# A change to a kernel

A Trainium2 kernel in Tile. Each change is traced through the code before it is run; then its result is given, and at the end why.

## The inputs

From the reference program:

~~~python
D_MODEL = 2048
BATCH = 1
SEQ = 256
DEPTH = 1
SB_HEADS = 8
SB_HEAD_DIM = 128
SB_WIDTH = SB_HEADS * SB_HEAD_DIM
Q_BLOCK = 128
S5_WIDTH = 1024
S5_GROUP = 16
S5_GROUPS = S5_WIDTH // S5_GROUP
S5_STATE = 64
ML_HEADS = 4
ML_HEAD_DIM = 256
ML_WIDTH = ML_HEADS * ML_HEAD_DIM
ML_CHUNK = 64
ML_CONV = 4
N_GROUPS = 4
EXPERTS_PER_GROUP = 8
N_EXPERTS = N_GROUPS * EXPERTS_PER_GROUP
TOP_K = 2
EXPERT_FF = 256
EPS = 1e-6
IN_SIZES = (SB_WIDTH, SB_WIDTH, SB_WIDTH,
            S5_WIDTH,
            ML_WIDTH, ML_WIDTH, ML_WIDTH, ML_WIDTH,
            ML_HEADS, ML_HEADS,
            D_MODEL, D_MODEL, D_MODEL)
IN_COLS = sum(IN_SIZES)
kernel_name = "hybrid_sb_s5_mlstm_hmoe_adaln"
~~~

The reference program's inputs, by name, type and shape:

~~~text
x: float32 [1, 256, 2048]
c: float32 [1, 2048]
norm_mix_g: float32 [1, 2048]
norm_moe_g: float32 [1, 2048]
final_g: float32 [2048]
w_ada: float32 [1, 2048, 12288]
b_ada: float32 [1, 12288]
w_in: float32 [1, 2048, 14344]
ml_conv: float32 [1, 4, 2048]
ml_i_bias: float32 [1, 4]
ml_f_bias: float32 [1, 4]
s5_lam_re: float32 [1, 64, 64]
s5_lam_im: float32 [1, 64, 64]
s5_log_dt: float32 [1, 64]
s5_b_re: float32 [1, 64, 64, 16]
s5_b_im: float32 [1, 64, 64, 16]
s5_c_re: float32 [1, 64, 16, 64]
s5_c_im: float32 [1, 64, 16, 64]
s5_d: float32 [1, 1024]
s5_w_glu: float32 [1, 1024, 1024]
p_sb: float32 [1, 1024, 2048]
p_s5: float32 [1, 1024, 2048]
p_ml: float32 [1, 1024, 2048]
w_out: float32 [1, 2048, 2048]
moe_w_group: float32 [1, 2048, 4]
moe_b_group: float32 [1, 4]
moe_w_router: float32 [1, 2048, 32]
moe_b_router: float32 [1, 32]
moe_w1: float32 [1, 32, 2048, 256]
moe_w3: float32 [1, 32, 2048, 256]
moe_w2: float32 [1, 32, 256, 2048]
~~~

## The kernel

This version passes the check below. Parts that the changes do not touch are left out, as marked.

~~~python
import math
from contextlib import ExitStack
import numpy as np
import concourse.bass as bass
import concourse.tile as tile
from concourse import mybir
from concourse._compat import with_exitstack
F32 = mybir.dt.float32
F32R = mybir.dt.float32r
I32 = mybir.dt.int32
AF = mybir.ActivationFunctionType
ALU = mybir.AluOpType
AX = mybir.AxisListType
PSUM = bass.MemoryType.PSUM
P = 128
D = 2048
T = 256
W = 1024
NE = 32
FF = 256
# ... lines 21 to 36 left out
def kernel_body(ctx: ExitStack, tc: tile.TileContext, A, out, dbg=None):
# ... lines 38 to 43 left out
    ps = pool("ps", bufs=4, space=PSUM)
    def psum(tag, name):
        return ps.tile([P, 512], F32, tag=tag, name=name)
# ... lines 47 to 73 left out
    hT = [cp.tile([P, 16, T], F32R, tag=f"H{i}", name=f"hT{i}") for i in range(2)]
    def load_raw(src_ap, shape, name, rp=None, bufs=None):
        raw = (rp or st).tile([P, 2048], F32, tag="raw", bufs=bufs, name=name)
# ... lines 77 to 86 left out
    def split(src, shape, name):
        hi = st.tile([P, 1024], F32R, tag="hi", name=name + "h")
        lo = st.tile([P, 1024], F32R, tag="lo", name=name + "l")
        names = "abc"[:len(shape)]
        kw = {names[i]: shape[i] for i in range(len(shape))}
        hv, lv = hi, lo
        if len(shape) > 1:
            pat = f"p ({' '.join(names)}) -> p {' '.join(names)}"
            hv, lv = hi.rearrange(pat, **kw), lo.rearrange(pat, **kw)
        nc.scalar.copy(out=hv, in_=src)
        nc.vector.tensor_tensor(out=lv, in0=src, in1=hv.bitcast(F32), op=ALU.subtract)
        return hv, lv
    def wsplit(src_ap, name):
        raw = load_raw(src_ap, (4, 512), name)
        parts = [split(raw[:, 2 * h:2 * h + 2, :], (2, 512), f"{name}_{h}") for h in range(2)]
        return lambda kk: (parts[kk // 2][0][:, kk % 2], parts[kk // 2][1][:, kk % 2])
    def mm3(o, lhs, rhs, start, stop, **kw):
        nc.tensor.matmul(o, lhsT=lhs[0], rhs=rhs[0], start=start, stop=False, **kw)
        nc.tensor.matmul(o, lhsT=lhs[0], rhs=rhs[1], start=False, stop=False, **kw)
        nc.tensor.matmul(o, lhsT=lhs[1], rhs=rhs[0], start=False, stop=stop, **kw)
# ... lines 107 to 110 left out
    class ChanChunk:
        def __init__(self, name, src, nk, mov, tag, evac):
            self.name, self.src, self.nj, self.mov, self.tag, self.evac = name, src, nk // 4, mov, tag, evac
        def step(self, j):
# ... lines 115 to 118 left out
            for kk in range(4):
                wh, wl = w(kk)
# ... lines 121 to 133 left out
    class TokChunk:
        def __init__(self, name, src, nk, mov, tag, evac):
            self.name, self.src, self.nj, self.mov, self.tag, self.evac = name, src, nk // 4, mov, tag, evac
        def run(self):
            b = [psum(self.tag, f"{self.name}_b{i}") for i in range(2)]
            for j in range(self.nj):
                w = wsplit(self.src(j), f"{self.name}_w{j}")
                for kk in range(4):
                    wh, wl = w(kk)
# ... lines 143 to 154 left out
    def transpose(o, i, n):
        nc.tensor.transpose(o, i, ident[:n, :n])
    def scoped(name, **kw):
        es = ExitStack()
        return es, es.enter_context(tc.tile_pool(name=name, bufs=1, reuse_waits="tile", **kw))
# ... lines 160 to 163 left out
    modc = cp.tile([P, 6, 16], F32, name="modc")
    G1 = cp.tile([P, 16], F32, name="G1")
    def ada_cols(v, acc, ncols, kcols):
        pt = psum("ms", f"adac{v}_{kcols}")
        n = ncols // 128
        for q in range(n):
            blk, kk = divmod(q, 4)
# ... lines 171 to 174 left out
    def ada_first(v, j):
        acc = pbp.tile([P, 1024], F32, tag="acc", bufs=1, name=f"acc{v}_{j}")
        a = acc[:, :512]
        for jr in range(4):
            raw = load_raw(A["w_ada"][512 * jr:512 * jr + 512, v * D + 512 * j:v * D + 512 * j + 512]
# ... lines 180 to 187 left out
    def ada_rest():
        for v in (2, 3, 4, 5):
            for half in range(2):
                acc = pbp.tile([P, 1024], F32, tag="acc", bufs=1, name=f"accr{v}_{half}")
                for jr in range(4):
                    for kp in range(2):
                        c0 = v * D + 1024 * half
                        raw = load_raw(A["w_ada"][512 * jr:512 * jr + 512, c0:c0 + 1024]
# ... lines 196 to 211 left out
        for tt in range(2):
            junk = st.tile([P, D], F32, tag="raw", name=f"junk{tt}")
            nc.scalar.activation(junk, x_sb[:, tt, :], AF.Square, accum_out=ss[:, tt:tt + 1])
        nc.scalar.activation(rstd, ss, AF.Sqrt, bias=eps_t, scale=1.0 / D)
        nc.vector.reciprocal(rstd, rstd)
        for tt in range(2):
            nc.vector.tensor_scalar(x_sb[:, tt, :], x_sb[:, tt, :], rstd[:, tt:tt + 1], None, op0=ALU.mult)
    def hT_block(j):
        sl = slice(4 * j, 4 * j + 4)
# ... lines 221 to 223 left out
        for kp in range(2):
            pt = psum("ms", f"xT{j}_{kp}").rearrange("p (k t) -> p k t", k=2)
            for q in range(2):
                kk = 2 * kp + q
# ... lines 228 to 230 left out
            for q in range(2):
                kk = 2 * kp + q
                k = 4 * j + kk
                nc.scalar.activation(h[:, kk, :], pt[:, q, :], AF.Identity, bias=modc[:, 0, k:k + 1],
                                     scale=G1[:, k:k + 1])
        nc.scalar.copy(out=hT[0][:, sl, :], in_=h)
# ... lines 237 to 239 left out
    def s5_params():
# ... lines 241 to 254 left out
        V = nc.vector
        xr, xi = t32(), t32()
        V.tensor_tensor(out=v2(xr), in0=v2(lre), in1=dtb, op=ALU.mult)
        V.tensor_tensor(out=v2(xi), in0=v2(lim), in1=dtb, op=ALU.mult)
# ... lines 259 to 276 left out
        V.tensor_tensor(out=cm1, in0=sh, in1=sh, op=ALU.mult)
# ... lines 278 to 284 left out
        V.tensor_tensor(out=em, in0=em, in1=xc, op=ALU.mult)
        V.tensor_tensor(out=mk, in0=xc, in1=xr, op=ALU.is_equal)
        V.tensor_scalar(em2, er, 1.0, None, op0=ALU.subtract)
        V.tensor_tensor(out=em, in0=em, in1=em2, op=ALU.subtract)
        V.tensor_tensor(out=em, in0=em, in1=mk, op=ALU.mult)
        V.tensor_tensor(out=em, in0=em, in1=em2, op=ALU.add)
        nr, ni, lr = t32(), t32(), t32()
        V.tensor_tensor(out=nr, in0=em, in1=cm1, op=ALU.mult)
        V.tensor_tensor(out=nr, in0=nr, in1=em, op=ALU.add)
        V.tensor_tensor(out=nr, in0=nr, in1=cm1, op=ALU.add)
        V.tensor_tensor(out=ni, in0=er, in1=sn, op=ALU.mult)
        V.tensor_scalar(lr, cm1, 1.0, None, op0=ALU.add)
        V.tensor_tensor(out=lr, in0=lr, in1=er, op=ALU.mult)
        dn, t1, cr, ci = t32(), t32(), t32(), t32()
        V.tensor_tensor(out=dn, in0=lre, in1=lre, op=ALU.mult)
        V.tensor_tensor(out=t1, in0=lim, in1=lim, op=ALU.mult)
        V.tensor_tensor(out=dn, in0=dn, in1=t1, op=ALU.add)
        V.reciprocal(dn, dn)
        V.tensor_tensor(out=cr, in0=nr, in1=lre, op=ALU.mult)
        V.tensor_tensor(out=t1, in0=ni, in1=lim, op=ALU.mult)
        V.tensor_tensor(out=cr, in0=cr, in1=t1, op=ALU.add)
        V.tensor_tensor(out=cr, in0=cr, in1=dn, op=ALU.mult)
        V.tensor_tensor(out=ci, in0=ni, in1=lre, op=ALU.mult)
        V.tensor_tensor(out=t1, in0=nr, in1=lim, op=ALU.mult)
        V.tensor_tensor(out=ci, in0=ci, in1=t1, op=ALU.subtract)
        V.tensor_tensor(out=ci, in0=ci, in1=dn, op=ALU.mult)
        pt = psum("ms", "s5c")
# ... lines 312 to 319 left out
        V.tensor_copy(out=LI, in_=pt[:, 32:64])
        V.tensor_scalar(LIn, pt[:, 32:64], -1.0, None, op0=ALU.mult)
        V.tensor_copy(out=cf, in_=pt[:, 64:128].rearrange("p (r j) -> p r j", r=2))
# ... lines 323 to 352 left out
        for r, nm in enumerate(("s5_c_re", "s5_c_im")):
# ... lines 354 to 358 left out
            for u4 in range(2):
# ... lines 360 to 362 left out
                nc.scalar.copy(out=CT[:, 4 * u4:4 * u4 + 4, r, :], in_=pt)
# ... lines 364 to 367 left out
        pt = psum("ms", "stgT")
        transpose(pt[:, :72], stg, 72)
        tapd = cp.tile([P, 72], F32, name="tapd")
        V.tensor_copy(out=tapd, in_=pt[:, :72])
        s5["tap"] = tapd[:, :64].rearrange("p (w c) -> p w c", w=4)
        s5["d"] = tapd[:, 64:72]
    def ev_copy(dst, c0, scale=None):
        def f(i, b):
            o = dst[:, c0 + 2 * i:c0 + 2 * i + 2, :]
            if scale is None:
                nc.scalar.copy(out=o, in_=b)
            else:
                nc.scalar.activation(o, b, AF.Copy, scale=scale)
        return f
    def ev_conv(dst, c0, q0):
        def f(i, b):
            for m in range(2):
# ... lines 385 to 389 left out
                for s in range(1, 4):
                    nc.vector.scalar_tensor_tensor(o[:, s:], b[:, m, :T - s], tap[:, 3 - s, col:col + 1],
                                                   o[:, s:], op0=ALU.mult, op1=ALU.add)
            o2 = dst[:, 2 * i:2 * i + 2, :]
            nc.scalar.activation(o2, o2, AF.Silu)
        return f
    def ev_tok(dst):
        def f(tt, b):
            nc.scalar.copy(out=dst[:, tt, :], in_=b)
        return f
    TB = 128
    def s5_run():
# ... lines 402 to 405 left out
        V = nc.vector
        for tb in range(T // TB):
# ... lines 408 to 410 left out
            for r in range(2):
                for u4 in range(2):
                    bank = [psum("ms", f"bub{tb}_{r}_{u4}_{q}").rearrange("p (u t) -> p u t", u=4)
                            for q in range(4)]
                    for uu in range(4):
                        ut = 4 * u4 + uu
                        for q in range(4):
                            sl = slice(32 * q, 32 * q + 32)
                            nc.tensor.matmul(bank[q][:, uu, :], lhsT=BT[sl, ut, r, :],
                                             rhs=u_sb[sl, ut, t0:t0 + TB], start=True, stop=True)
                    for q in range(4):
                        nc.scalar.copy(out=buv[:, r, 4 * u4:4 * u4 + 4, q, :], in_=bank[q])
                    yield
            for t in range(TB):
                cur = bu[:, :, :, t]
# ... lines 426 to 434 left out
                V.tensor_tensor(out=pp, in0=pp, in1=qq, op=ALU.add)
                V.tensor_tensor(out=cur, in0=cur, in1=pp, op=ALU.add)
# ... lines 437 to 440 left out
            for u4 in range(2):
                pt = psum("ms", f"yc{tb}_{u4}").rearrange("p (u t) -> p u t", u=4)
                for uu in range(4):
                    ut = 4 * u4 + uu
                    for q in range(4):
                        sl = slice(32 * q, 32 * q + 32)
# ... lines 447 to 449 left out
                for uu in range(4):
                    ut = 4 * u4 + uu
                    o = u_sb[:, ut, t0:t0 + TB]
                    V.scalar_tensor_tensor(o, o, s5["d"][:, ut:ut + 1], pt[:, uu, :], op0=ALU.mult, op1=ALU.add)
# ... lines 454 to 457 left out
        nc.scalar.copy(out=ygs[0], in_=yg)
        V.tensor_tensor(out=ygs[1], in0=yg, in1=ygs[0].bitcast(F32), op=ALU.subtract)
        s5["ygs"] = ygs
        yield
    def glu_chunk(c4, ysp):
        def ev(i, b):
            sg = pbp.tile([P, 2, T], F32, tag="sgb", bufs=2, name=f"glu{c4}_{i}")
# ... lines 465 to 467 left out
            nc.scalar.copy(out=ysp[0][:, c:c + 2, :], in_=sg)
            nc.vector.tensor_tensor(out=ysp[1][:, c:c + 2, :], in0=sg, in1=ysp[0][:, c:c + 2, :].bitcast(F32),
                                    op=ALU.subtract)
        ChanChunk(f"glu{c4}", rows_kp(A["s5_w_glu"], 512 * c4), 8, s5["ygs"], "mm", ev).run()
    ml = {}
    p1 = None
    def gates_chunk():
# ... lines 475 to 479 left out
        wh = p1.tile([P, 16, 8], F32R, name="wifh")
        wl = p1.tile([P, 16, 8], F32R, name="wifl")
        nc.scalar.copy(out=wh, in_=wif)
        nc.vector.tensor_tensor(out=wl, in0=wif, in1=wh.bitcast(F32), op=ALU.subtract)
# ... lines 484 to 486 left out
        pt = psum("ms", "gif")
        for k in range(16):
            mm3(pt[:8, :T], (wh[:, k, :], wl[:, k, :]), (hT[0][:, k, :], hT[1][:, k, :]), k == 0, k == 15)
        g8 = p1.tile([8, T], F32, name="g8")
        nc.scalar.activation(g8, pt[:8, :T], AF.Identity, bias=bias8)
# ... lines 492 to 494 left out
        V = nc.vector
        e4 = p1.tile([4, T], F32, name="e4")
        nc.scalar.activation(e4, f4, AF.Abs)
        nc.scalar.activation(e4, e4, AF.Exp, scale=-1.0)
        nc.scalar.activation(e4, e4, AF.Ln, bias=ones[:4, 0:1])
        V.scalar_tensor_tensor(f4, f4, 0.0, e4, op0=ALU.min, op1=ALU.subtract)
        on4 = cp.tile([4, T], F32, name="on4")
        nc.gpsimd.memset(on4, 1.0)
        V.tensor_tensor_scan(e4, on4, f4, 0.0, op0=ALU.mult, op1=ALU.add)
        F4 = e4
        a4 = i4
        V.tensor_tensor(out=a4, in0=i4, in1=F4, op=ALU.subtract)
        M4 = p1.tile([4, T], F32, name="M4")
        V.tensor_tensor_scan(M4, on4, a4, 0.0, op0=ALU.mult, op1=ALU.max)
        em4 = F4
        V.tensor_tensor(out=em4, in0=F4, in1=M4, op=ALU.add)
        nc.scalar.activation(em4, em4, AF.Exp, scale=-1.0)
        pa = psum("ms", "aT")
# ... lines 513 to 515 left out
        V.tensor_copy(out=acol, in_=pa[:, :8].rearrange("p (s h) -> p s h", s=2))
        ml["M4"], ml["em4"], ml["acol"] = M4, em4, acol
    SEG = ((0, 0, 256), (256, 128, 256))
    def mlstm_den(den_ps, h, hh, S):
        for s in range(2):
            o, t0, t1 = SEG[s]
            nc.tensor.matmul(den_ps[:4, t0:t1], lhsT=colsel[:, h, :], rhs=S[:, o:o + t1 - t0],
                             start=(hh == 0 and s == 0), stop=(hh == 1 and s == 1), skip_group_check=True)
    def mlstm_scores(qt, kt, h, hh):
        V = nc.vector
        pm = psum("ms", f"Mb{h}")
        nc.tensor.matmul(pm[:, :T], lhsT=sel4[:, h, :], rhs=ml["M4"], start=True, stop=True)
        E = p1.tile([P, 384], F32, tag="E", bufs=2, name=f"mlE{h}")
        for s in range(2):
            o, t0, t1 = SEG[s]
            V.tensor_scalar(E[:, o:o + t1 - t0], pm[:, t0:t1], ml["acol"][:, s, h:h + 1], 0.0,
                            op0=ALU.subtract, op1=ALU.max)
        nc.scalar.activation(E, E, AF.Exp, scale=-1.0)
        for o in (0, 256):
            V.tensor_tensor(out=E[:, o:o + 128], in0=E[:, o:o + 128], in1=le, op=ALU.mult)
        pk = psum("ms", f"kq{h}")
        for s in range(2):
            o, t0, t1 = SEG[s]
            for d in range(2):
                nc.tensor.matmul(pk[:, o:o + t1 - t0], lhsT=kt[:, 2 * hh + d, 128 * s:128 * s + 128],
                                 rhs=qt[:, 2 * hh + d, t0:t1], start=(d == 0), stop=(d == 1))
        S = p1.tile([P, 384], F32, tag="mlS", bufs=2, name=f"mlS{h}")
        V.scalar_tensor_tensor(S, pk[:, :384], 256.0 ** -0.5, E, op0=ALU.mult, op1=ALU.mult)
        return S
    def mlstm_out(h, hh, S, v_sb, o_sb, rec4, yd):
        V = nc.vector
        pn = psum("ms", f"num{h}").rearrange("p (v t) -> p v t", v=2)
        for vt in range(2):
            c0 = 256 * hh + 128 * vt
# ... lines 550 to 553 left out
        pr = psum("ms", f"rb{h}")
        nc.tensor.matmul(pr[:, :T], lhsT=sel4[:, h, :], rhs=rec4, start=True, stop=True)
        y = p1.tile([P, 2, T], F32, tag="mly", name=f"mly{h}")
        for vt in range(2):
            V.tensor_tensor(out=y[:, vt, :], in0=o_sb[:, 2 * hh + vt, :], in1=pr[:, :T], op=ALU.mult)
        V.tensor_tensor(out=y, in0=y, in1=pn, op=ALU.mult)
        nc.gpsimd.dma_start(out=yd[:, 2 * h:2 * h + 2, :], in_=y)
    def mlstm_rec(den_ps):
        V = nc.vector
        r4 = p1.tile([4, T], F32, tag="f4", name="r4")
        nc.scalar.activation(r4, den_ps[:4, :T], AF.Abs)
        V.tensor_tensor(out=r4, in0=r4, in1=ml["em4"], op=ALU.max)
        V.reciprocal(r4, r4)
        return r4
    def sb_head(h, hh, qt, kt, v_sb, yd):
        V = nc.vector
        pz = psum("ms", f"z{h}")
        for s in range(2):
            o, t0, t1 = SEG[s]
            nc.tensor.matmul(pz[:, o:o + t1 - t0], lhsT=kt[:, hh, 128 * s:128 * s + 128], rhs=qt[:, hh, t0:t1],
                             start=True, stop=True)
        z = pz[:, :384]
        l = p1.tile([P, 384], F32, tag="E", bufs=2, name=f"sbl{h}")
        nc.scalar.activation(l, z, AF.Abs)
        nc.scalar.activation(l, l, AF.Exp, scale=-1.0)
        nc.scalar.activation(l, l, AF.Ln, bias=ones[:, 0:1])
        sp = p1.tile([P, 384], F32, tag="sbs", bufs=2, name=f"sbs{h}")
        V.scalar_tensor_tensor(sp, z, 0.0, l, op0=ALU.max, op1=ALU.add)
        V.scalar_tensor_tensor(l, z, 0.0, l, op0=ALU.min, op1=ALU.subtract)
        for o in (0, 256):
            V.tensor_tensor(out=sp[:, o:o + 128], in0=sp[:, o:o + 128], in1=lt, op=ALU.mult)
        pr = psum("ms", f"rest{h}")
# ... lines 586 to 588 left out
        V.tensor_tensor(out=l, in0=l, in1=pr[:, :384], op=ALU.subtract)
# ... lines 590 to 592 left out
        py = psum("ms", f"sy{h}")
        for s in range(2):
            o, t0, t1 = SEG[s]
            nc.tensor.matmul(py[:, t0:t1], lhsT=v_sb[:, s, 128 * hh:128 * hh + 128], rhs=l[:, o:o + t1 - t0],
                             start=(s == 0), stop=(s == 1))
        y = p1.tile([P, T], F32, tag="sby", bufs=2, name=f"sby{h}")
        nc.scalar.copy(out=y, in_=py[:, :T])
# ... lines 600 to 607 left out
    early = [ChanChunk(f"u{i}", rows4(w_in, COL["u"] + 512 * i), 16, hT, "mm", ev_copy(u_sb, 4 * i))
# ... lines 609 to 618 left out
    for _ in s5g:
# ... lines 620 to 646 left out
    for i in range(2):
        mq, mk = qk_tile("mlq", i), qk_tile("mlk", i)
        for nm, t in (("mlq", mq), ("mlk", mk)):
            ChanChunk(f"{nm}{i}", rows4(w_in, COL[nm] + 512 * i), 16, hT, "mm",
                      ev_conv(t, 4 * i, 8 * (nm == "mlk"))).run()
        SS = [mlstm_scores(mq, mk, 2 * i + hh, hh) for hh in range(2)]
        mv = p1.tile([P, 2, 512], F32, tag=f"v{i}", name=f"mlv{i}")
        TokChunk(f"mlv{i}", rows4(w_in, COL["mlv"] + 512 * i), 16, hT, "mm", ev_tok(mv)).run()
        den = psum("ms", f"den{i}")
        for hh in range(2):
            mlstm_den(den, 2 * i + hh, hh, SS[hh])
        rec4 = mlstm_rec(den)
        mo = p1.tile([P, 4, T], F32, tag=f"o{i}", name=f"mlo{i}")
        ChanChunk(f"mlo{i}", rows4(w_in, COL["mlo"] + 512 * i), 16, hT, "mm", ev_sig(mo)).run()
        for hh in range(2):
            mlstm_out(2 * i + hh, hh, SS[hh], mv, mo, rec4, ymld)
    for i in range(2):
        sq, sk = qk_tile("sbq", i), qk_tile("sbk", i)
        for nm, t, sc in (("sbq", sq, 128.0 ** -0.5), ("sbk", sk, None)):
            ChanChunk(f"{nm}{i}", rows4(w_in, COL[nm] + 512 * i), 16, hT, "mm", ev_copy(t, 0, sc)).run()
        sv = p1.tile([P, 2, 512], F32, tag=f"v{i}", name=f"sbv{i}")
        TokChunk(f"sbv{i}", rows4(w_in, COL["sbv"] + 512 * i), 16, hT, "mm", ev_tok(sv)).run()
        for hh in range(4):
            todo.append(lambda h=4 * i + hh, hh=hh, sq=sq, sk=sk, sv=sv: sb_head(h, hh, sq, sk, sv, ysbd))
# ... lines 671 to 677 left out
    def ytiles(nm):
        return [pz["p"].tile([P, 8, T], F32R, tag=f"Y{i}", bufs=2, name=f"{nm}{i}") for i in range(2)]
    def yload(nm, yd):
        y = ytiles(nm)
        raw = load_raw(yd, (8, T), nm + "r")
        nc.scalar.copy(out=y[0], in_=raw)
        nc.vector.tensor_tensor(out=y[1], in0=raw, in1=y[0].bitcast(F32), op=ALU.subtract)
        return y
    def branch(bi, g, pmat, mk, late):
        ysp = None if late else mk()
        for c4 in range(4):
            sgs = []
            def ev_g(i, b, c4=c4, sgs=sgs):
                sg = pbp.tile([P, 2, T], F32, tag="sgb", bufs=2, name=f"sg{g}{c4}{i}")
                nc.scalar.activation(sg, b, AF.Sigmoid)
                sgs.append(sg)
            def ev_p(i, b, c4=c4, sgs=sgs):
# ... lines 695 to 699 left out
                else:
                    nc.vector.tensor_tensor(out=sg, in0=sg, in1=b, op=ALU.mult)
                    nc.vector.tensor_tensor(out=mt, in0=mt, in1=sg, op=ALU.add)
            ChanChunk(f"{g}{c4}", rows4(w_in, COL[g] + 512 * c4), 16, hT, "mm", ev_g).run()
            if ysp is None:
# ... lines 705 to 708 left out
            ChanChunk(f"p{g}{c4}", rows_kp(A[pmat], 512 * c4), 8, ysp, "mm", ev_p).run()
    branch(0, "g_ml", "p_ml", lambda: yload("yml", ymld), True)
    branch(1, "g_sb", "p_sb", lambda: yload("ysb", ysbd), False)
    for _ in s5r:
# ... lines 713 to 720 left out
    for _ in adag:
# ... lines 722 to 725 left out
    for c4 in range(4):
        sl = slice(4 * c4, 4 * c4 + 4)
        nc.scalar.copy(out=mh[0][:, sl, :], in_=mT[:, sl, :])
        nc.vector.tensor_tensor(out=mh[1][:, sl, :], in0=mT[:, sl, :], in1=mh[0][:, sl, :].bitcast(F32),
                                op=ALU.subtract)
# ... lines 731 to 733 left out
    V = nc.vector
    pd = pool("pd", bufs=1, reuse_waits="tile")
    x1 = pd.tile([P, 2, D], F32, name="x1")
    nc.sync.dma_start(out=x1, in_=A["x"].rearrange("(t p) d -> p t d", p=P))
    grow = dr.tile([2, D], F32, name="grow")
    def gate_row(i, v):
        nc.gpsimd.dma_start(out=grow[i].rearrange("(j q k) -> q j k", q=P, k=4),
                            in_=modc[:, v, :].rearrange("p (j k) -> p j k", k=4))
        dst = pd.tile([P, D], F32, tag="gb", name=f"gb{v}")
        nc.gpsimd.dma_start(out=dst, in_=grow[i].rearrange("(o c) -> o c", o=1).to_broadcast([P, D]))
        return dst
    gb1 = gate_row(0, 2)
    wr = pd.tile([P, 16, 36], F32, name="wr")
    for nm, n, o in (("moe_w_group", 4, 0), ("moe_w_router", 32, 4)):
        wt = pd.tile([P, 4, 4 * n], F32, tag="jk", bufs=2, name=f"{nm}_t")
        nc.gpsimd.dma_start(out=wt, in_=A[nm].rearrange("(j p k) c -> p j (k c)", p=P, k=4))
        nc.gpsimd.tensor_copy(out=wr[:, :, o:o + n], in_=wt.rearrange("p j (k c) -> p (j k) c", k=4))
    rb = pd.tile([1, 36], F32, name="rb")
    nc.gpsimd.dma_start(out=rb[:, 0:4], in_=A["moe_b_group"].rearrange("(o c) -> o c", o=1))
    nc.gpsimd.dma_start(out=rb[:, 4:36], in_=A["moe_b_router"].rearrange("(o c) -> o c", o=1))
    G2 = cp.tile([P, 16], F32, name="G2")
    V.scalar_tensor_tensor(G2, modc[:, 4, :], 1.0, gmoe.rearrange("p j k -> p (j k)"), op0=ALU.add, op1=ALU.mult)
    wg = pd.tile([P, 16, 36], F32, name="wg")
    V.tensor_tensor(out=wg, in0=wr, in1=G2[:, :, None].to_broadcast([P, 16, 36]), op=ALU.mult)
    ssp = cp.tile([P, 2, 4], F32, name="ssp")
    L2 = pd.tile([P, 36], F32, name="L2")
    def shift_logits():
        pt = psum("ms", "l2r")
        for k in range(16):
            nc.tensor.matmul(pt[:1, :36], lhsT=modc[:, 3, k:k + 1], rhs=wr[:, k, :], start=(k == 0), stop=(k == 15))
        row = pd.tile([1, 36], F32, name="l2row")
        V.tensor_tensor(out=row, in0=pt[:1, :36], in1=rb, op=ALU.add)
        pt = psum("ms", "l2b")
        nc.tensor.matmul(pt[:, :36], lhsT=ones[0:1, :], rhs=row, start=True, stop=True)
        V.tensor_copy(out=L2, in_=pt[:, :36])
    L1 = pd.tile([P, 2, 36], F32, name="L1")
    def ev_out(c4):
        def f(tt, b):
            sl = slice(512 * c4, 512 * c4 + 512)
            tmp = pd.tile([P, 512], F32, tag="jk", bufs=2, name=f"ot{c4}{tt}")
            V.tensor_tensor(out=tmp, in0=b, in1=gb1[:, sl], op=ALU.mult)
            V.tensor_tensor(out=x1[:, tt, sl], in0=x1[:, tt, sl], in1=tmp, op=ALU.add)
            sq = pd.tile([P, 512], F32, tag="sq", name=f"sq1_{c4}{tt}")
            nc.scalar.activation(sq, x1[:, tt, sl], AF.Square, accum_out=ssp[:, tt, c4:c4 + 1])
            pt = psum("ms", f"x1T{c4}{tt}").rearrange("p (k t) -> p k t", k=4)
            for kk in range(4):
                transpose(pt[:, kk, :], x1[:, tt, 512 * c4 + kk:512 * c4 + 512:4], P)
            xt = pd.tile([P, 4, 128], F32, tag="x1T", bufs=2, name=f"x1Ts{c4}{tt}")
            V.tensor_copy(out=xt, in_=pt)
            pt = psum("ms", f"logits{c4}{tt}")
            for kk in range(4):
                nc.tensor.matmul(pt[:, :36], lhsT=xt[:, kk, :], rhs=wg[:, 4 * c4 + kk, :], start=(kk == 0),
                                 stop=(kk == 3))
            if c4 == 0:
                V.tensor_copy(out=L1[:, tt, :], in_=pt[:, :36])
            else:
                V.tensor_tensor(out=L1[:, tt, :], in0=L1[:, tt, :], in1=pt[:, :36], op=ALU.add)
# ... lines 791 to 793 left out
    for c4 in range(4):
        TokChunk(f"wo{c4}", rows_kp(A["w_out"], 512 * c4), 16, mh, "mm", ev_out(c4)).run()
    def rstd_of(ssparts, nm):
        r = cp.tile([P, 2], F32, name=nm)
        V.tensor_reduce(out=r, in_=ssparts, axis=AX.X, op=ALU.add)
        nc.scalar.activation(r, r, AF.Sqrt, bias=eps_t, scale=1.0 / D)
# ... lines 800 to 803 left out
    def sm(shape, nm):
        return pd.tile(shape, F32, name=nm)
    lg = sm([P, 2, 36], "lg")
    for tt in range(2):
        V.scalar_tensor_tensor(lg[:, tt, :], L1[:, tt, :], r2[:, tt:tt + 1], L2, op0=ALU.mult,
                               op1=ALU.add)
    G = lg[:, :, 0:4]
    E = lg[:, :, 4:36].rearrange("p t (g e) -> p t g e", g=4)
    def first_max(src, n, iot, nm):
        mx = sm([P, 2], nm + "mx")
        V.tensor_reduce(out=mx, in_=src, axis=AX.X, op=ALU.max)
        oh = sm([P, 2, n], nm + "oh")
        mn = sm([P, 2], nm + "mn")
        V.tensor_tensor(out=oh, in0=src, in1=mx[:, :, None].to_broadcast([P, 2, n]), op=ALU.is_equal)
        V.scalar_tensor_tensor(oh, oh, -100.0, iot[:, None, :].to_broadcast([P, 2, n]), op0=ALU.mult, op1=ALU.add)
        V.tensor_reduce(out=mn, in_=oh, axis=AX.X, op=ALU.min)
        V.tensor_tensor(out=oh, in0=oh, in1=mn[:, :, None].to_broadcast([P, 2, n]), op=ALU.is_equal)
        return mx, oh
    gm, oh = first_max(G, 4, iota4, "g")
    prk = psum("ms", "rank")
    nc.tensor.matmul(prk[:, 0:4], lhsT=lt, rhs=oh[:, 0, :], start=True, stop=True)
    nc.tensor.matmul(prk[:, 4:8], lhsT=ones, rhs=oh[:, 0, :], start=True, stop=False)
    nc.tensor.matmul(prk[:, 4:8], lhsT=lt, rhs=oh[:, 1, :], start=False, stop=True)
    xs = [cp.tile([P, 2, D], F32R, tag=f"H{i}", name=f"xs{i}") for i in range(2)]
    def xs_piece(tt, c):
        sl = slice(1024 * c, 1024 * c + 1024)
        nc.scalar.activation(xs[0][:, tt, sl], x1[:, tt, sl], AF.Copy, scale=r2[:, tt:tt + 1])
        V.scalar_tensor_tensor(xs[1][:, tt, sl], x1[:, tt, sl], r2[:, tt:tt + 1], xs[0][:, tt, sl].bitcast(F32),
                               op0=ALU.mult, op1=ALU.subtract)
    xs_piece(0, 0)
    rk4 = sm([P, 2, 4], "rk4")
    V.tensor_tensor(out=rk4, in0=prk[:, :8].rearrange("p (t g) -> p t g", t=2), in1=oh, op=ALU.mult)
    rank = sm([P, 2], "rank_t")
    V.tensor_reduce(out=rank, in_=rk4, axis=AX.X, op=ALU.add)
    sel = pd.tile([P, 2, 4, 128], F32R, name="sel")
    def sel_group(g):
        for tt in range(2):
            V.tensor_scalar(sel[:, tt, g, :], iota, rank[:, tt:tt + 1], oh[:, tt, g:g + 1], op0=ALU.is_equal,
                            op1=ALU.mult)
    sel_group(0)
# ... lines 844 to 873 stand in the diff
    gw = sm([P, 2], "gw")
    V.tensor_reduce(out=gw, in_=ex, axis=AX.X, op=ALU.add)
    V.reciprocal(gw, gw)
    eg4 = sm([P, 2, 8, 4], "eg4")
    V.tensor_tensor(out=eg4, in0=E.rearrange("p t g e -> p t e g"),
                    in1=oh[:, :, None, :].to_broadcast([P, 2, 8, 4]), op=ALU.mult)
    eg = sm([P, 2, 8], "eg")
    V.tensor_reduce(out=eg, in_=eg4, axis=AX.X, op=ALU.add)
    v1, oh1 = first_max(eg, 8, iota8, "e1")
    e2 = sm([P, 2, 8], "e2")
    V.scalar_tensor_tensor(e2, oh1, -3.0e38, eg, op0=ALU.mult, op1=ALU.add)
    v2, oh2 = first_max(e2, 8, iota8, "e2_")
    dd = sm([P, 2], "dd")
    V.tensor_tensor(out=dd, in0=v2, in1=v1, op=ALU.subtract)
    nc.scalar.activation(dd, dd, AF.Exp)
    w1t = sm([P, 2], "w1t")
    V.tensor_scalar(w1t, dd, 1.0, None, op0=ALU.add)
    V.reciprocal(w1t, w1t)
    V.tensor_tensor(out=w1t, in0=w1t, in1=gw, op=ALU.mult)
    V.tensor_tensor(out=dd, in0=dd, in1=w1t, op=ALU.mult)
    V.tensor_tensor(out=oh1, in0=oh1, in1=w1t[:, :, None].to_broadcast([P, 2, 8]), op=ALU.mult)
    V.tensor_tensor(out=oh2, in0=oh2, in1=dd[:, :, None].to_broadcast([P, 2, 8]), op=ALU.mult)
    within = sm([P, 2, 8], "within")
    V.tensor_tensor(out=within, in0=oh1, in1=oh2, op=ALU.add)
    gg = pd.tile([P, 4, 8], F32, name="gg")
    def slot_gates(g):
        pg = psum("ms", f"gg{g}")
        for tt in range(2):
            nc.tensor.matmul(pg[:, :8], lhsT=sel[:, tt, g, :].bitcast(F32), rhs=within[:, tt, :],
                             start=(tt == 0), stop=(tt == 1))
        V.tensor_copy(out=gg[:, g, :], in_=pg[:, :8])
    def sel_T(g):
        pt = psum("ms", f"selT{g}")
        for tt in range(2):
            transpose(pt[:, 128 * tt:128 * tt + 128], sel[:, tt, g, :].bitcast(F32), P)
        o = pd.tile([P, T], F32R, tag="selT", bufs=2, name=f"selTs{g}")
        nc.scalar.copy(out=o, in_=pt[:, :T])
        return o
# ... lines 912 to 914 left out
    cnt_ps = psum("ms", "cnt")
    for tt in range(2):
        nc.tensor.matmul(cnt_ps[:1, 0:4], lhsT=ones[:, 0:1], rhs=oh[:, tt, :], start=(tt == 0), stop=(tt == 1))
    big = pd.tile([1, 4], F32, name="big")
    cnt2 = pd.tile([1, 2], F32, name="cnt2")
    V.tensor_reduce(out=cnt2[:, 0:1], in_=cnt_ps[:1, 0:4], axis=AX.X, op=ALU.max)
    V.tensor_scalar(big, cnt_ps[:1, 0:4], 128.5, 8.0, op0=ALU.is_ge, op1=ALU.mult)
    V.tensor_tensor(out=big, in0=big, in1=iota4[:1], op=ALU.mult)
    V.tensor_reduce(out=cnt2[:, 1:2], in_=big, axis=AX.X, op=ALU.max)
    cnti = pd.tile([1, 2], I32, name="cnti")
    V.tensor_copy(out=cnti, in_=cnt2)
    nraw = [0]
    def moe_raw(name):
        nraw[0] += 1
        rp = st if nraw[0] % 5 in (0, 2, 4) else pd
        return rp.tile([P, 2048], F32, tag="raw", bufs=3 if rp is st else 2, name=name)
    def moe_w13(e, j):
        raw = moe_raw(f"w13_{e}_{j}").rearrange("p (w k f) -> p w k f", w=2, k=4)
        for wi, nm in enumerate(("moe_w1", "moe_w3")):
            nc.sync.dma_start(out=raw[:, wi], in_=A[nm][e, 512 * j:512 * j + 512, :]
                              .rearrange("(p k) f -> p k f", k=4))
        parts = [split(raw[:, :, 2 * h:2 * h + 2, :].rearrange("p w k f -> p k w f"), (2, 2, 256),
                       f"w13_{e}_{j}_{h}") for h in range(2)]
# ... lines 938 to 988 stand in the diff
        V.tensor_tensor(out=t, in0=py[c], in1=gb2[:, sl], op=ALU.mult)
        nc.scalar.copy(out=yh[0][:, sl], in_=t)
        V.tensor_tensor(out=yh[1][:, sl], in0=t, in1=yh[0][:, sl].bitcast(F32), op=ALU.subtract)
    def combine(lhs, rhs, nm, c, after=None):
        sl = slice(512 * c, 512 * c + 512)
        for tt in range(2):
            pt = psum("ms", f"sc{nm}{tt}{c}")
            for i, r in enumerate(rhs):
                nc.tensor.matmul(pt, lhsT=lhs[:, 128 * tt:128 * tt + 128], rhs=r[:, sl],
                                 start=(i == 0), stop=(i == len(rhs) - 1))
            V.tensor_tensor(out=x1[:, tt, sl], in0=x1[:, tt, sl], in1=pt, op=ALU.add)
            if after is not None:
                after(c, tt, sl)
    def overflow():
        load = dict(min_val=0, skip_runtime_bounds_check_because="counted in the kernel")
        _, (nmax,) = nc.values_load_multi_w_load_instructions(cnti[0:1, 0:1], max_val=T, **load)
        with tc.If(nmax > 128):
            _, (e0,) = nc.values_load_multi_w_load_instructions(cnti[0:1, 1:2], engines=[mybir.EngineType.SP],
                                                                max_val=24, **load)
            rk2 = pd.tile([P, 2], F32, name="rk2")
            V.tensor_scalar(rk2, rank, 128.0, None, op0=ALU.subtract)
            so = pd.tile([P, 2, 128], F32R, tag="x1T", bufs=2, name="so")
            for tt in range(2):
                V.tensor_scalar(so[:, tt, :], iota, rk2[:, tt:tt + 1], None, op0=ALU.is_equal)
            soT = pd.tile([P, T], F32, tag="x1T", bufs=2, name="soT")
            pt = psum("ms", "soTp")
            for tt in range(2):
                transpose(pt[:, 128 * tt:128 * tt + 128], so[:, tt, :].bitcast(F32), P)
            nc.scalar.copy(out=soT, in_=pt[:, :T])
            go = pd.tile([P, 8], F32, name="go")
            pt = psum("ms", "gop")
# ... lines 1020 to 1023 left out
            xo = pd.tile([P, 16, P], F32, tag="XG0", bufs=2, name="xo")
            for k in range(16):
                c0 = 512 * (k // 4) + k % 4
                pt = psum("ms", f"xo{k}")
                for i in range(2):
                    for tt in range(2):
                        nc.tensor.matmul(pt[:, :128], lhsT=xs[i][:, tt, c0:c0 + 509:4], rhs=so[:, tt, :],
                                         start=(i == 0 and tt == 0), stop=(i == 1 and tt == 1))
                nc.scalar.activation(xo[:, k, :], pt[:, :128], AF.Identity, bias=modc[:, 3, k:k + 1],
                                     scale=G2[:, k:k + 1])
            py2 = [psum("mm", f"yo{c}") for c in range(4)]
            for el in range(8):
                ph = psum("ms", f"ho{el}")
                for j in range(4):
                    raw = st.tile([P, 2048], F32, tag="raw", name=f"o13_{el}_{j}")
                    rv = raw.rearrange("p (w k f) -> p w k f", w=2, k=4)
                    for wi, nm in enumerate(("moe_w1", "moe_w3")):
                        nc.sync.dma_start(out=rv[:, wi], in_=A[nm][bass.ds(e0 + el, 1), 512 * j:512 * j + 512, :]
                                          .rearrange("o (p k) f -> p (o k) f", k=4))
                    for kk in range(4):
                        k = 4 * j + kk
                        nc.tensor.matmul(ph, lhsT=xo[:, k, :], rhs=rv[:, :, kk, :], start=(k == 0), stop=(k == 15))
                s1 = pd.tile([P, FF], F32, tag="s1", bufs=2, name=f"so1_{el}")
                nc.scalar.activation(s1, ph[:, :FF], AF.Silu)
                V.scalar_tensor_tensor(s1, ph[:, FF:], go[:, el:el + 1], s1, op0=ALU.mult, op1=ALU.mult)
                pt = psum("ms", f"hoT{el}")
                for f in range(2):
                    transpose(pt[:, 128 * f:128 * f + 128], s1[:, 128 * f:128 * f + 128], P)
                ho = pd.tile([P, 2, P], F32, tag="hh0", bufs=2, name=f"ho_{el}")
                nc.scalar.copy(out=ho, in_=pt[:, :T].rearrange("p (f s) -> p f s", f=2))
                for f in range(2):
                    raw = st.tile([P, 2048], F32, tag="raw", name=f"o2_{el}_{f}")
                    nc.sync.dma_start(out=raw, in_=A["moe_w2"][bass.ds(e0 + el, 1), 128 * f:128 * f + 128, :]
                                      .rearrange("o p n -> p (o n)"))
                    for c in range(4):
                        nc.tensor.matmul(py2[c], lhsT=ho[:, f, :], rhs=raw[:, 512 * c:512 * c + 512],
                                         start=(el == 0 and f == 0), stop=(el == 7 and f == 1))
            yo = pd.tile([P, D], F32, tag="XG1", bufs=2, name="yo")
            for c in range(4):
                V.tensor_tensor(out=yo[:, 512 * c:512 * c + 512], in0=py2[c], in1=gb2[:, 512 * c:512 * c + 512],
# ... lines 1064 to 1090 stand in the diff
    ss3 = cp.tile([P, 2, 4], F32, name="ss3")
# ... lines 1092 to 1098 stand in the diff
    r3 = rstd_of(ss3, "r3")
    for tt in range(2):
        for h in range(2):
            sl = slice(1024 * h, 1024 * h + 1024)
            V.scalar_tensor_tensor(x1[:, tt, sl], x1[:, tt, sl], r3[:, tt:tt + 1], fg[:, sl], op0=ALU.mult,
                                   op1=ALU.mult)
            nc.sync.dma_start(out=out[128 * tt:128 * tt + 128, sl], in_=x1[:, tt, sl])
_SHAPES = dict(
    x=(T, D), c=(D,), norm_mix_g=(D,), norm_moe_g=(D,), final_g=(D,), w_ada=(D, 6 * D), b_ada=(6 * D,),
    w_in=(D, 14344), ml_conv=(4, 2 * W), ml_i_bias=(4,), ml_f_bias=(4,), s5_lam_re=(64, 64), s5_lam_im=(64, 64),
    s5_log_dt=(64,), s5_b_re=(64, 64, 16), s5_b_im=(64, 64, 16), s5_c_re=(64, 16, 64), s5_c_im=(64, 16, 64),
    s5_d=(W,), s5_w_glu=(W, W), p_sb=(W, D), p_s5=(W, D), p_ml=(W, D), w_out=(D, D), moe_w_group=(D, 4),
    moe_b_group=(4,), moe_w_router=(D, 32), moe_b_router=(32,), moe_w1=(NE, D, FF), moe_w3=(NE, D, FF),
    moe_w2=(NE, FF, D))
def kernel(**inputs):
    import concourse.bacc as bacc
    from concourse.bass_utils import run_bass_kernel_spmd
    nc = bacc.Bacc("TRN2", target_bir_lowering=False, num_devices=1)
    arrays, args = {}, {}
    for name, shape in list(_SHAPES.items()) + [("consts", (P, CONST_COLS))]:
# ... lines 1119 to 1122 left out
    out = nc.dram_tensor("out_0_dram", (T, D), F32, kind="ExternalOutput").ap()
# ... lines 1124 to 1126 left out
    return r.results[0]["out_0_dram"].reshape(1, T, D)
~~~

## The check

Each version is built for the chip and then run in the instruction-level simulator with its race detector on. The run must end, and the outputs must be finite and agree with the reference within bounds. A version can fail by a data race, a semaphore race, a deadlock, NaN or inf, wrong values, a read of memory that it has not written, or a refusal by the build. The simulator fills memory that was never written with NaN and refuses most reads of bytes that still belong to an earlier tile. Tile gives a tile its slot at its first write; tiles of one tag take their slots in the order in which the code first writes them, while other ready work may be reordered; a deadlock over slots is found when the kernel is built.

## Change 1, to the kernel above

~~~diff
--- before.py
+++ after.py
@@ -844,30 +844,31 @@
     xs_piece(1, 0)
     xs_piece(0, 1)
     xs_piece(1, 1)
-    def gather(g):
-        XG = [pd.tile([P, 16, P], F32R, tag=f"XG{i}", bufs=2, name=f"XG{i}_{g}") for i in range(2)]
-        for j in range(4):
-            pt = psum("ms", f"xg{g}{j}").rearrange("p (k s) -> p k s", k=4)
-            for kk in range(4):
-                for i in range(2):
-                    for tt in range(2):
-                        nc.tensor.matmul(pt[:, kk, :], lhsT=xs[i][:, tt, 512 * j + kk:512 * j + 512:4],
-                                         rhs=sel[:, tt, g, :], start=(i == 0 and tt == 0),
-                                         stop=(i == 1 and tt == 1))
-            h = pd.tile([P, 4, P], F32, tag="x1T", bufs=2, name=f"hg{g}{j}")
-            for kk in range(4):
-                k = 4 * j + kk
-                if kk % 2 == 0:
-                    nc.scalar.activation(h[:, kk, :], pt[:, kk, :], AF.Identity, bias=modc[:, 3, k:k + 1],
-                                         scale=G2[:, k:k + 1])
-                else:
-                    V.tensor_scalar(h[:, kk, :], pt[:, kk, :], G2[:, k:k + 1], modc[:, 3, k:k + 1], op0=ALU.mult,
-                                    op1=ALU.add)
-            xh, xl = (XG[i][:, 4 * j:4 * j + 4, :] for i in range(2))
-            nc.scalar.copy(out=xh, in_=h)
-            V.tensor_tensor(out=xl, in0=h, in1=xh.bitcast(F32), op=ALU.subtract)
-        return XG
-    XG = gather(0)
+    def gather_tiles(g):
+        return [pd.tile([P, 16, P], F32R, tag=f"XG{i}", bufs=2, name=f"XG{i}_{g}") for i in range(2)]
+    def gather(XG, g, j):
+        pt = psum("ms", f"xg{g}{j}").rearrange("p (k s) -> p k s", k=4)
+        for kk in range(4):
+            for i in range(2):
+                for tt in range(2):
+                    nc.tensor.matmul(pt[:, kk, :], lhsT=xs[i][:, tt, 512 * j + kk:512 * j + 512:4],
+                                     rhs=sel[:, tt, g, :], start=(i == 0 and tt == 0),
+                                     stop=(i == 1 and tt == 1))
+        h = pd.tile([P, 4, P], F32, tag="x1T", bufs=2, name=f"hg{g}{j}")
+        for kk in range(4):
+            k = 4 * j + kk
+            if kk % 2 == 0:
+                nc.scalar.activation(h[:, kk, :], pt[:, kk, :], AF.Identity, bias=modc[:, 3, k:k + 1],
+                                     scale=G2[:, k:k + 1])
+            else:
+                V.tensor_scalar(h[:, kk, :], pt[:, kk, :], G2[:, k:k + 1], modc[:, 3, k:k + 1], op0=ALU.mult,
+                                op1=ALU.add)
+        xh, xl = (XG[i][:, 4 * j:4 * j + 4, :] for i in range(2))
+        nc.scalar.copy(out=xh, in_=h)
+        V.tensor_tensor(out=xl, in0=h, in1=xh.bitcast(F32), op=ALU.subtract)
+    XG = gather_tiles(0)
+    for j in range(4):
+        gather(XG, 0, j)
     ex = sm([P, 2, 4], "ex")
     V.tensor_tensor(out=ex, in0=G, in1=gm[:, :, None].to_broadcast([P, 2, 4]), op=ALU.subtract)
     nc.scalar.activation(ex, ex, AF.Exp)
@@ -938,51 +939,51 @@
         def get(kk):
             return tuple(parts[kk // 2][i][:, kk % 2].rearrange("p w f -> p (w f)") for i in range(2))
         return get
-    def expert_in(e, XG):
-        g, el = divmod(e, 8)
-        ph = psum("ms", f"h{e}")
-        for j in range(4):
-            w = moe_w13(e, j)
+    class Expert:
+        def __init__(self, e, XG):
+            self.e, self.XG = e, XG
+            self.g, self.el = divmod(e, 8)
+            self.ph = psum("ms", f"h{e}")
+        def step_in(self, j):
+            w = moe_w13(self.e, j)
             for kk in range(4):
                 k = 4 * j + kk
-                mm3(ph, (XG[0][:, k, :], XG[1][:, k, :]), w(kk), k == 0, k == 15)
-        s1 = pd.tile([P, FF], F32, tag="s1", bufs=2, name=f"s1_{e}")
-        nc.scalar.activation(s1, ph[:, :FF], AF.Silu)
-        V.scalar_tensor_tensor(s1, ph[:, FF:], gg[:, g, el:el + 1], s1, op0=ALU.mult, op1=ALU.mult)
-        pt = psum("ms", f"hT{e}")
-        for f in range(2):
-            transpose(pt[:, 128 * f:128 * f + 128], s1[:, 128 * f:128 * f + 128], P)
-        hh = [pd.tile([P, 2, 128], F32R, tag=f"hh{i}", bufs=2, name=f"hh{i}_{e}") for i in range(2)]
-        pv = pt[:, :256].rearrange("p (f s) -> p f s", f=2)
-        nc.scalar.copy(out=hh[0], in_=pv)
-        V.tensor_tensor(out=hh[1], in0=pv, in1=hh[0].bitcast(F32), op=ALU.subtract)
-        return hh
-    def expert_out(e, hh, py):
-        el = e % 8
-        w = []
-        for f in range(2):
+                mm3(self.ph, (self.XG[0][:, k, :], self.XG[1][:, k, :]), w(kk), k == 0, k == 15)
+        def hidden(self):
+            e, ph = self.e, self.ph
+            s1 = pd.tile([P, FF], F32, tag="s1", bufs=2, name=f"s1_{e}")
+            nc.scalar.activation(s1, ph[:, :FF], AF.Silu)
+            V.scalar_tensor_tensor(s1, ph[:, FF:], gg[:, self.g, self.el:self.el + 1], s1, op0=ALU.mult, op1=ALU.mult)
+            self.s1 = s1
+        def hidden_T(self):
+            e, s1 = self.e, self.s1
+            pt = psum("ms", f"hT{e}")
+            for f in range(2):
+                transpose(pt[:, 128 * f:128 * f + 128], s1[:, 128 * f:128 * f + 128], P)
+            self.hh = hh = [pd.tile([P, 2, 128], F32R, tag=f"hh{i}", bufs=2, name=f"hh{i}_{e}") for i in range(2)]
+            pv = pt[:, :256].rearrange("p (f s) -> p f s", f=2)
+            nc.scalar.copy(out=hh[0], in_=pv)
+            V.tensor_tensor(out=hh[1], in0=pv, in1=hh[0].bitcast(F32), op=ALU.subtract)
+        def step_out(self, f, py):
+            e, el, hh = self.e, self.el, self.hh
             raw = moe_raw(f"w2_{e}_{f}")
             nc.sync.dma_start(out=raw, in_=A["moe_w2"][e, 128 * f:128 * f + 128, :])
-            w.append(raw)
-        for f in range(2):
             for half in range(2):
-                wh, wl = split(w[f][:, 1024 * half:1024 * half + 1024], (1024,), f"w2s_{e}_{f}_{half}")
+                wh, wl = split(raw[:, 1024 * half:1024 * half + 1024], (1024,), f"w2s_{e}_{f}_{half}")
                 for c in range(2):
                     sl = slice(512 * c, 512 * c + 512)
                     mm3(py[2 * half + c], (hh[0][:, f], hh[1][:, f]), (wh[:, sl], wl[:, sl]),
                         el == 0 and f == 0, el == 7 and f == 1)
-    def last_out(e, hh, py):
-        w = []
-        for half in range(2):
+        def last_out(self, half, py):
+            e, hh = self.e, self.hh
             raw = moe_raw(f"w2_{e}_{half}").rearrange("p (f c) -> p f c", f=2)
             nc.sync.dma_start(out=raw, in_=A["moe_w2"][e, :, 1024 * half:1024 * half + 1024]
                               .rearrange("(f p) c -> p f c", p=P))
-            w.append(raw)
-        for c in range(4):
-            sl = slice(512 * (c % 2), 512 * (c % 2) + 512)
-            wh, wl = split(w[c // 2][:, :, sl], (2, 512), f"w2s_{e}_{c}")
-            for f in range(2):
-                mm3(py[c], (hh[0][:, f], hh[1][:, f]), (wh[:, f], wl[:, f]), False, f == 1)
+            for c in (2 * half, 2 * half + 1):
+                sl = slice(512 * (c % 2), 512 * (c % 2) + 512)
+                wh, wl = split(raw[:, :, sl], (2, 512), f"w2s_{e}_{c}")
+                for f in range(2):
+                    mm3(py[c], (hh[0][:, f], hh[1][:, f]), (wh[:, f], wl[:, f]), False, f == 1)
     def evac(yh, g, py, c):
         sl = slice(512 * c, 512 * c + 512)
         t = pd.tile([P, 512], F32, tag="jk", bufs=2, name=f"yt{g}_{c}")
@@ -1064,27 +1065,44 @@
                                 op=ALU.mult)
             for c in range(4):
                 combine(soT, [yo], "o", c)
-    pend = None
-    for g in range(4):
-        py = [psum("mm", f"y{g}_{c}") for c in range(4)]
-        cur, XGn = XG, None
-        for el in range(8):
-            e = 8 * g + el
-            hh = expert_in(e, cur)
-            (last_out if e == NE - 1 else expert_out)(e, hh, py)
-            if el == 0 and pend is not None:
-                sT = sel_T(g - 1)
-                for c in range(4):
-                    combine(sT, pend, str(g - 1), c)
-            if el == 4 and g < 3:
+    def ytiles2(g):
+        return [pd.tile([P, D], F32R, tag=f"Y{i}", name=f"yh{i}_{g}") for i in range(2)]
+    XGs = {0: XG}
+    ex = Expert(0, XG)
+    ex.step_in(0)
+    pend = py = None
+    for e in range(NE):
+        g, el = divmod(e, 8)
+        done = el == 0 and g > 0
+        if done:
+            pend = ytiles2(g - 1)
+        for j in range(1, 4):
+            ex.step_in(j)
+            if done:
+                for c in ((0, 1), (2,), (3,))[j - 1]:
+                    evac(pend, g - 1, py, c)
+        if e == 24:
+            overflow()
+        ex.hidden()
+        if el == 0:
+            py = [psum("mm", f"y{g}_{c}") for c in range(4)]
+        if done:
+            sT = sel_T(g - 1)
+        if el in (1, 2) and g > 0:
+            for c in (2 * el - 2, 2 * el - 1):
+                combine(sT, pend, str(g - 1), c)
+        if 3 <= el <= 6 and g < 3:
+            if el == 3:
+                XGs[g + 1] = gather_tiles(g + 1)
                 slot_gates(g + 1)
-                XG = gather(g + 1)
-        if g < 3:
-            pend = [pd.tile([P, D], F32R, tag=f"Y{i}", name=f"yh{i}_{g}") for i in range(2)]
-            for c in range(4):
-                evac(pend, g, py, c)
-        if g == 2:
-            overflow()
+            gather(XGs[g + 1], g + 1, el - 3)
+        cur = ex
+        if e + 1 < NE:
+            ex = Expert(e + 1, XGs[(e + 1) // 8])
+            ex.step_in(0)
+        cur.hidden_T()
+        for f in range(2):
+            (cur.last_out if e == NE - 1 else cur.step_out)(f, py)
     sT = sel_T(3)
     fg = pd.tile([P, D], F32, tag="XG0", bufs=2, name="fg")
     nc.gpsimd.dma_start(out=fg, in_=A["final_g"].rearrange("(o c) -> o c", o=1).to_broadcast([P, D]))
@@ -1092,7 +1110,7 @@
     def square(c, tt, sl):
         sq = pd.tile([P, 512], F32, tag="sq", name=f"sq{tt}{c}")
         nc.scalar.activation(sq, x1[:, tt, sl], AF.Square, accum_out=ss3[:, tt, c:c + 1])
-    pend = [pd.tile([P, D], F32R, tag=f"Y{i}", name=f"yh{i}_3") for i in range(2)]
+    pend = ytiles2(3)
     for c in range(4):
         evac(pend, 3, py, c)
         combine(sT, pend, "3", c, square)
~~~

### Trace

1. The hunks in order.
 - Hunk 1: `gather(g)` becomes `gather_tiles(g)` (tags XG0/XG1, bufs 2) plus `gather(XG, g, j)` (tag "ms" PSUM, tag x1T). Group 0 still runs all four j at once.
 - Hunk 2: `expert_in`/`expert_out`/`last_out` become class `Expert`, with `ph` (ms), `s1` (bufs 2), `hh0/hh1` (bufs 2), raws from `moe_raw`, and hi/lo splits. Each w2 raw is now loaded directly before its splits.
 - Hunk 3: the main loop is software pipelined over e. `step_in(0)` of e+1 comes before `hidden_T` of e; evac, combine, gather and `overflow()` move. Tags include mm, ms, Y0/Y1, selT, XG.
 - Hunk 4: `ytiles2(3)` replaces the inline list, with the same tags and names.

2. Python names. `ex` was the softmax tile; its last printed use is `V.tensor_reduce(out=gw, in_=ex...)`, before it is rebound to `Expert(0, XG)`. Methods reach `gg`, `V`, `st`, `pd` through the enclosing function, and `mm3`, `split`, `moe_w13` are already defined. `py` is None until e = 0, where `py = [psum("mm", ...)]` runs before `step_out`. `self.s1` is set in `hidden` and `self.hh` in `hidden_T`, both before their readers.

3. Gather indices. For g < 3, `3 <= el <= 6` gives j = 0, 1, 2, 3, so k = 0..15 of `XG[g+1]` are all written. The first reader of XG_1 is `Expert(8, XGs[1]).step_in(0)`, built in iteration e = 7, after el = 6. It reads k = 0..3, which j = 0 wrote at e = 3. XG_3 is written at e = 19..22 and read from iteration 23. Every k has its writer first.

4. Do two XG slots suffice? XG_2 is first written at e = 11, when XG_0 and XG_1 hold the slots. The last reader of XG_0 is `step_in(3)` of e = 7, so that slot is released. XG_3 at e = 19 takes XG_1's, last read at e = 15. In `overflow()` at e = 24, `xo` and `yo` need one slot each: XG_2's last read was `step_in(3)` of e = 23, while XG_3 stays live in the other. `fg` later takes the slot that `xo` held. This closes.

5. Output accumulators, tag mm, 4 slots.
 - e = 0: py_0 is written by `step_out` with start at `el == 0 and f == 0`. f = 0 touches all four banks through half 0/1 and c 0/1. The stop is at el = 7, f = 1.
 - e = 8: `done`, and `evac(pend, 0, py, c)` runs for c = 0, 1 after j = 1, c = 2 after j = 2, c = 3 after j = 3. `py` is rebound only afterwards, so evac reads the old tiles. They are complete, as iteration 7 ended with `step_out(1)`.
 - py_1 is first written in `step_out(0)` of e = 8, behind all four evacs.
 - e = 31: `last_out(0)` serves c = 0, 1 and `last_out(1)` serves c = 2, 3, f = 0 and 1 each, start False, stop at f = 1. The group's start was at e = 24. After the loop evac reads py_3. All banks get the sums of eight experts.

6. `overflow()` at e = 24 calls for four mm tiles, `py2`. Could py_2 still hold them? c = 0..3 were evacuated during j = 1..3 of this same iteration, and py_3 is created after the call. Four slots are free, so this holds.

7. PSUM tag ms, 4 slots. `ph` of e+1 is first written by `step_in(0)` before `hT{e}`, and is held until `hidden` of the next iteration. Only `hT{e}` is written between them in ordinary iterations: two live. sel_T, combines, slot_gates and gathers come after `hidden` has read the old ph and before the new one.
 The exception is e = 24: ph_24 is full but not yet read while `overflow()` runs. Inside, `soTp`, `gop`, the 16 `xo{k}` and the tiles of `combine` cycle one at a time, and the `ho` and `hoT` tiles are at most two at once; with ph_24 that makes at most three of four. Does a held slot block cycling? A slot comes from the pool of free ones at first write, so the other three serve. ph_24's group closed at k = 15 before the branch, and two live tiles never share a bank. By the Trainium skill's PSUM page a start clears has_written bits only in its own bank, so ph_24 keeps its data.

8. Other tags across that conditional. hh_23 was consumed by `step_out(1)` in iteration 23, so `ho` in hh0 fits. s1_24 is not yet written. The raws and hi/lo of e = 24 were consumed by `step_in(3)`, and no raw of e = 25 is asked for yet. x1T holds `so` and `soT`, with the last gather h from e = 22 finished. pend_2 sits in Y0/Y1, which the printed overflow lines do not use. The additions to x1 commute with group 2's combine. Lines 1020 to 1023 are left out, but the diff does not alter them.

9. Y and selT. pend_0 is written in e = 8 and combined in e = 9 (c = 0, 1) and e = 10 (c = 2, 3). pend_1 is first written in e = 16, later than those reads, so one slot per tag is enough. At e = 24 pend_2 is written, read at 25 and 26, and `ytiles2(3)` follows the loop. `sT` of g-1 is made at el = 0 and read at el 1 and 2; bufs 2 covers it. Each of the four column blocks is combined once per group.

10. Gates. `slot_gates(g+1)` runs at el = 3; the first read of `gg[:, g+1, 0]` is in `hidden` of e = 8(g+1). Group 0's fill and the other sel groups stand in or near lines 912 to 914, left out, and the diff does not change them. `hidden` reads gg on VectorE for its own g and el, as before.

11. Raws and splits: could pipelining make a slot cycle? `moe_raw` still counts 6 raws per expert over two pools. Each is loaded, split and released before the next is demanded in code order. hi/lo are consumed by the matmuls that directly follow, including `step_in(0)` of e+1, whose destination is its own ph. No SBUF tile waits on a later first write in its own tag, so the earliest pending instruction can always obtain its slot. Removing the paired w2 load shortens holding.

12. Operands. Transposes and matmuls write PSUM from SBUF. `hidden` reads ph on ScalarE and VectorE with one PSUM tensor input and two-operand forms as before. `hh[1]` takes PSUM `pv` and SBUF `hh[0]`, whose writer is the copy just before. Nothing goes to GpSimd, no dtype is new, and no tag grows.

13. Weighing: no fault was found. The riskiest new access is ph_24 held over the conditional block in `overflow()`, closed by three live ms tiles against `bufs=4` and by the group's stop at k = 15. Next is `evac` spread through `step_in` of the next group, closed by the rebinding of `py` after it. The remaining doubt is how the builder treats a PSUM tile live across the conditional. The forecast is a pass.

Verdict before the run: it passes the check (chance of passing: 87 in 100).

### Result

The version deadlocked.

~~~text
DeadlockException: Deadlock detected!
Tile soTp_16102 (needed by I-16092, BassTileConditionalBlock from kernel.py::1006) is waiting for a slot of tag 'ms' of pool 'ps' (bufs=4); only 1 of that tag's slots is held (by h24_15923), but this control-flow block can't start until as many are free as its body uses.
Tile w2_25_0_16839 (needed by I-16840, InstDMACopy from kernel.py::970) is waiting for a slot of tag 'raw' of pool 'pd' (bufs=2); all of that tag's slots are held by w13_25_2_16743, w2_24_1_16698.
If the tiles on a line above must be live at the same time, raise bufs= for their tag or give some of them another tag.
  line 1142, in kernel: with tile.TileContext(nc) as tc:
~~~

## Trying a fix

The first line says that the block at `tc.If(nmax > 128)` needs as many 'ms' slots free as its body uses. The body writes over twenty 'ms' tiles in turn, so it asks for all four. `h24` holds one: `step_in(0)` of expert 24 runs in iteration 23, and `hidden` reads `ph` only after `overflow()`. Step 7 counted three live tiles, which is not the rule. The second line is a consequence: `w2_24_1` and `w13_25_2` hold both `pd` raws, and their consumers stand behind the block. The hoisted `step_in(0)` and the place of `overflow()` set this off. The block needs py_2 evacuated and no 'ms' tile live. Behind `hidden`, `s1_24` would hold an 's1' slot; behind `hidden_T`, `hh0_24` an 'hh0' slot. Only the boundary before expert 24 serves.

~~~diff
--- before.py
+++ after.py
@@ -1077,11 +1077,15 @@
         if done:
             pend = ytiles2(g - 1)
+        if e == 24:
+            for c in range(4):
+                evac(pend, g - 1, py, c)
+            overflow()
+            ex = Expert(e, XGs[g])
+            ex.step_in(0)
         for j in range(1, 4):
             ex.step_in(j)
-            if done:
+            if done and e != 24:
                 for c in ((0, 1), (2,), (3,))[j - 1]:
                     evac(pend, g - 1, py, c)
-        if e == 24:
-            overflow()
         ex.hidden()
         if el == 0:
@@ -1098,5 +1102,5 @@
             gather(XGs[g + 1], g + 1, el - 3)
         cur = ex
-        if e + 1 < NE:
+        if e + 1 < NE and e != 23:
             ex = Expert(e + 1, XGs[(e + 1) // 8])
             ex.step_in(0)
~~~

At the block, `h23`, `hT23` and py_2 have had their last readers, so all 'ms' and 'mm' slots can come free, as can 's1', 'hh0' and the `st` raws. `XG0_3` and the Y tiles stay held, as in the passing kernel, and `xo` needs one XG0 slot. Expert 24 still gets all sixteen k, and each py_2 bank is evacuated once. The other experts stay pipelined and no space is added. A second hidden slot wait is the remaining risk. Chance of passing: 90 in 100.

The patched version passed the check.

The pass confirms that the boundary before expert 24 serves; the patched version was not run on a chip. The patch cures the fault. It gives up the early `step_in(0)` of expert 24 and spreading `evac` of group 2. No run tested these apart. "Only the boundary before expert 24 serves" is too strong: a separate `s1` tag for `so1_{el}` could allow the place behind `hidden`, though that was not run.

## Why change 1 failed

The deciding rule is the one that the message states for tag 'ms': where, as here, the body's tiles of a tag are all its own, a control-flow block starts only when that tag has as many slots free as its whole body uses, even where the body's tiles are live one or two at a time.

The section on the fix does not say why `h24` cannot come free before the block. Ready work may be reordered, so code position alone need not hold `ex.hidden()` back. But its activation, which reads `ph`, is also the first write of `s1_24`, and the body's `so1_{el}` tiles share the tag `s1` and come earlier in code order. First writes of a tag follow that order. Both reads of `ph`, by the activation and by `V.scalar_tensor_tensor`, therefore wait for the block, and the block waits for the slot of `h24`. The message does not name this edge; it is the likely one.

Before the change, `overflow()` followed the four `evac` calls of group 2 and preceded the next `expert_in`, with no expert's accumulator open.

On a chip. The build stops while the instructions are being ordered, so no program exists and nothing reaches a chip.

The trace in hindsight. Step 7 reached the right place and closed it wrongly: "three of four" and "the other three serve". It assumed that the block takes slots one by one and needs only its peak of live tiles. Its body had to be set against the slots free at its start.

Step 8 noted "s1_24 is not yet written" as a comfort. With `so1_{el}` under the same tag, that is likely what keeps `hidden()` behind the block.

Step 11 is right that in code order each raw is loaded and split before the next is asked for. Its conclusion, that the earliest pending instruction can always obtain its slot, is false: it looked only at SBUF tags. Step 13 repeated the closure of step 7 and left the conditional as a doubt without testing it. The patched version has no expert's `ph` open at the block.

To carry over. When a change leaves tiles live across a conditional block, list them and compare each tag's free slots with what the whole body uses. Then check whether the instruction that releases a held tile stands behind the block, for instance through a shared tag.
